# A change to a kernel

A Trainium2 kernel in raw Bass. Each change is traced through the code before it is run; then its result is given, and at the end why.

## The inputs

From the reference program:

~~~python
D_MODEL = 1024
BATCH = 1
SEQ = 256
DEPTH = 2
DEC_BATCH = 1
DEC_SEQ = 256
PAST_LEN = 128
GRID_W = 64
Q_BLOCK = 128
ROPE_THETA = 10000.0
EPS = 1e-6
N_HEADS_A = 8
N_KV_HEADS_A = 2
HEAD_DIM_A = 64
N_HEADS_B = 8
QK_NOPE_DIM = 64
QK_ROPE_DIM = 32
V_DIM_B = 64
Q_LORA = 256
KV_LORA = 128
WIDTH_A = N_HEADS_A * HEAD_DIM_A
WIDTH_B = N_HEADS_B * V_DIM_B
D_MIX = WIDTH_A + WIDTH_B
KV_WIDTH_A = N_KV_HEADS_A * HEAD_DIM_A
D_IN = WIDTH_A + 2 * KV_WIDTH_A + Q_LORA + KV_LORA + QK_ROPE_DIM
D_FF = 2816
CONV_W = 3
N_MOD = 6
kernel_name = "hybrid_gqa_mla_convffn_encoder"
_drawn_inputs = setup_inputs
def setup_inputs(seed: int = 0) -> dict:
    key = jax.random.key(seed)
    ks = jax.random.split(key, 24)
    f32 = jnp.float32
    def nrm(k, shape, scale):
        return jax.random.normal(k, shape, f32) * scale
    def gain(k, shape):
        return 1.0 + 0.02 * jax.random.normal(k, shape, f32)
    return {
        "x_prompt": nrm(ks[0], (BATCH, SEQ, D_MODEL), 1.0),
        "x_sample": nrm(ks[1], (DEC_BATCH, DEC_SEQ, D_MODEL), 1.0),
        "c_prompt": nrm(ks[2], (BATCH, D_MODEL), 1.0),
        "c_sample": nrm(ks[3], (DEC_BATCH, D_MODEL), 1.0),
        "w_ada": nrm(ks[4], (DEPTH, D_MODEL, N_MOD * D_MODEL), 0.02),
        "b_ada": nrm(ks[5], (DEPTH, N_MOD * D_MODEL), 0.01),
        "g_attn": gain(ks[6], (DEPTH, D_MODEL)),
        "w_in": nrm(ks[7], (DEPTH, D_MODEL, D_IN), D_MODEL ** -0.5),
        "g_q_a": gain(ks[8], (DEPTH, HEAD_DIM_A)),
        "g_k_a": gain(ks[9], (DEPTH, HEAD_DIM_A)),
        "g_cq": gain(ks[10], (DEPTH, Q_LORA)),
        "w_uq": nrm(ks[11], (DEPTH, Q_LORA, N_HEADS_B * (QK_NOPE_DIM + QK_ROPE_DIM)), Q_LORA ** -0.5),
        "g_ckv": gain(ks[12], (DEPTH, KV_LORA)),
        "w_ukv": nrm(ks[13], (DEPTH, KV_LORA, N_HEADS_B * (QK_NOPE_DIM + V_DIM_B)), KV_LORA ** -0.5),
        "g_out_a": gain(ks[14], (DEPTH, WIDTH_A)),
        "g_out_b": gain(ks[15], (DEPTH, WIDTH_B)),
        "w_o": nrm(ks[16], (DEPTH, D_MIX, D_MODEL), D_MIX ** -0.5),
        "g_ffn": gain(ks[17], (DEPTH, D_MODEL)),
        "w_up": nrm(ks[18], (DEPTH, D_MODEL, 2 * D_FF), D_MODEL ** -0.5),
        "conv_w": nrm(ks[19], (DEPTH, CONV_W, 2 * D_FF), CONV_W ** -0.5),
        "conv_b": nrm(ks[20], (DEPTH, 2 * D_FF), 0.01),
        "w_down": nrm(ks[21], (DEPTH, D_FF, D_MODEL), D_FF ** -0.5),
        "g_final": gain(ks[22], (D_MODEL,)),
    }
def setup_inputs(seed=0):
    import zlib
    import numpy as np
    out = dict(_drawn_inputs(seed))
    spreads = {}
    factors = {'g_attn': 8.0,
     'g_q_a': 8.0,
     'g_k_a': 8.0,
     'g_cq': 8.0,
     'g_ckv': 6.842,
     'g_out_a': 7.082,
     'g_out_b': 7.209,
     'g_ffn': 5.532,
     'conv_b': 8.0,
     'g_final': 2.821}
    for name, (base, spread) in spreads.items():
        noise = np.random.default_rng([zlib.crc32(name.encode()), seed]).standard_normal(out[name].shape)
        drawn = base * np.exp(spread * noise) if base else spread * noise
        out[name] = __import__('jax').numpy.asarray(drawn.astype(out[name].dtype))
    for name, factor in factors.items():
        out[name] = (out[name] * factor).astype(out[name].dtype)
    return out
~~~

## The kernel

This version passes the check below. Parts that the changes do not touch are left out, as marked.

~~~python
from contextlib import ExitStack
import concourse.bass as bass
import numpy as np
from concourse import mybir
F32 = mybir.dt.float32
F32R = mybir.dt.float32r
ALU = mybir.AluOpType
ACT = mybir.ActivationFunctionType
AX_X = mybir.AxisListType.X
P = 128
D_MODEL = 1024
DEPTH = 2
SEQ = 256
NSEQ = 2
T = NSEQ * SEQ
TT = T // P
KD = D_MODEL // P
# ... lines 18 to 30 left out
N_MOD = 6
# ... lines 32 to 38 left out
CHUNKS = [(C_Q, HEADS * HD, 2), (C_CQ, Q_LORA + KV_LORA + ROT, 2), (C_K, 2 * KV_HEADS * HD, 4)]
S_CHUNK = [0, KD // 2, KD]
LAT_BANK = (2, 3, 2)
SLOT = 1024
RING = 4
GROUPS = [8, 8, 6]
S_IN = 0
S_UQ = S_IN + 10
S_UKV = S_UQ + 2
S_WO = S_UKV + 1
# ... lines 49 to 55 left out
SLOTS = _at
# ... lines 57 to 63 left out
PC_CW = PC_BADA + N_MOD * KD
PC_CB = PC_CW + 3 * 2 * FT
NPC = PC_CB + 2 * FT
SHIFT_A, SCALE_A, GATE_A, SHIFT_F, SCALE_F, GATE_F = range(N_MOD)
PAIRS = [("a", s, (p, p + 4)) for s in range(NSEQ) for p in range(4)]
PAIRS += [("b", s, (h, h + 1)) for s in range(NSEQ) for h in range(0, HEADS, 2)]
NP = len(PAIRS)
NA = NP // 2
def pair_tile(j):
# ... lines 73 to 102 stand in the diff
ADA_TAKES = {key: n for key, _, n in ADA_PLAN}
ADA_SLOT_AT = [0] * KD + [at for _, at, n in ADA_PLAN for _ in range(n)]
N_ADA = KD * len(ORDER)
assert len(ADA_SLOT_AT) == N_ADA, len(ADA_SLOT_AT)
AHEAD = 2 * RING
def behind(k):
    at = ADA_SLOT_AT[k - ADA_RING]
    if k < KD + ADA_RING:
        return RING + k - KD
    attention = at - at % SLOTS + S_WO - 1
    return min(at + AHEAD, attention + RING + 1) if at <= attention else at + AHEAD
ADA_BEHIND = [behind(k) for k in range(KD, N_ADA)]
# ... lines 115 to 117 left out
    use = {}
    def take(key, bank):
        use[key] = (bank, count[bank])
# ... lines 121 to 154 left out
def encoder_kernel(nc, x_t, x_rows, c_t, c_rows, w_slots, shift_slots, ada_slots, params, g_qk, g_fin, tables, q_table, ident_d, y_t):
    ctx = ExitStack()
    with ctx:
        base = [16512]
        def sem(name):
            return ctx.enter_context(nc.semaphore(name))
# ... lines 161 to 176 left out
        ada_raw = put("ada_raw", [P, 4, SLOT])
        c_all = put("c_all", [P, NSEQ, SLOT])
        ada_prod = put("ada_prod", [P, SLOT])
# ... lines 180 to 187 left out
        cact = put("cact", [P, KD, NSEQ])
# ... lines 189 to 192 left out
        ident = put("ident", [P, P])
# ... lines 194 to 203 left out
        rinv = put("rinv", [P, NP, 4])
        va = put("va", [P, TT, KV_HEADS, HD])
        tq = put("tq", [P, SEQ])
        scale1 = put("scale1", [P, KD])
# ... lines 208 to 221 left out
        prob = put("prob", [P, 2, 4, SEQ], at=at_att)
        prob_t = put("prob_t", [P, 2, 2, 2, SEQ], at=at_att + 8192)
        q_t = put("q_t", [P, 2, SEQ], at=at_att + 16384)
        ka_t = put("ka_t", [P, T], at=at_att + 18432)
        ssq_b = put("ssq_b", [P, T], at=at_att + 18432)
# ... lines 227 to 229 left out
        shift0 = put("shift0", [P, KD, SLOT], at=at_act)
        xn = put("xn", [P, 4, T], at=at_o)
        sq_x = put("sq_x", [P, 2, T], at=at_o + 10240)
        junk = put("junk", [P, 512], at=at_o)
        x_tok = put("x_tok", [P, TT, D_MODEL], at=at_proj)
        c_row = put("c_row", [P, D_MODEL], at=at_h)[0:NSEQ, :]
# ... lines 236 to 241 stand in the diff
        ps = ctx.enter_context(nc.psum_tensor("ps", [P, 8, 512], F32))
        def qk_stat(r, h0, nh):
# ... lines 244 to 274 left out
        hi_done = sem("hi_done")
        split_done = sem("split_done")
# ... lines 277 to 282 stand in the diff
        full = [sem(f"bank_full{b}") for b in range(8)]
        free = [sem(f"bank_free{b}") for b in range(8)]
# ... lines 285 to 306 left out
        qt_ready = sem("qt_ready")
# ... lines 308 to 311 left out
        s_full = sem("s_full")
        pt_full = sem("pt_full")
# ... lines 314 to 322 stand in the diff
        group_root = sem("group_root")
        on_ready = sem("on_ready")
# ... lines 325 to 338 left out
        def n_use(L, key):
            return USE[L][key][1]
        def wait_full(eng, L, key, plus=0):
            eng.wait_ge(full[bank(key)], n_use(L, key) + 1 + plus)
        def wait_free(eng, L, key, plus=0):
            n = n_use(L, key) + plus
            if type(n) is not int or n > 0:
                eng.wait_ge(free[bank(key)], n)
        def event(e):
            if e < KD // 2:
                return e, slice(0, T), ga_hi[:, e, :], ga_lo[:, e, :]
            s, p = divmod(e - KD // 2, KD // 2)
# ... lines 351 to 357 stand in the diff
        N_LOADS = 1
# ... lines 359 to 366 stand in the diff
                sp.dma_start(w_raw[:, j, :], w_slots[n]).then_inc(raw_landed[j], 16)
            def load_shift(k):
                sp.dma_start(shift0[:, k, :], shift_slots[k]).then_inc(shift0_landed[k], 16)
            def load_x(q):
                sp.dma_start(x[:, 2 * q:2 * q + 2, :], x_t[:, 2 * q:2 * q + 2, :]).then_inc(x_landed[q], 16)
            def load_rows(t):
                sp.dma_start(x_tok[:, t, :], x_rows[:, t, :]).then_inc(rows_landed[t], 16)
            sp.dma_start(cact[:], c_t).then_inc(c_landed, 16)
            sp.dma_start(c_row, c_rows).then_inc(c_landed, 16)
            sp.dma_start(ident[:], ident_d).then_inc(ident_landed, 16)
            load_ada(0, 0)
            sp.dma_start(par[:, 0, 0:PC_FIRST], params[:, 0, 0:PC_FIRST]).then_inc(par_first_landed, 16)
# ... lines 379 to 403 left out
            sp.dma_start(gqk[:], g_qk).then_inc(tables_landed, 16)
            sp.dma_start(tab[:], tables).then_inc(tables_landed, 16)
            sp.dma_start(tq[:], q_table).then_inc(q_table_landed, 16)
            load_x(3)
            load_shift(7)
            sp.dma_start(par[:, 0, PC_FIRST:], params[:, 0, PC_FIRST:]).then_inc(par_landed, 16)
            sp.dma_start(par[:, 1, :], params[:, 1, :]).then_inc(par_landed, 16)
            sp.dma_start(gfin[:], g_fin).then_inc(loaded, 16)
# ... lines 412 to 417 left out
            for s, k0, k1 in stores:
                c = slice(s * SEQ, (s + 1) * SEQ)
                sp.wait_ge(y_done, KD * s + k1)
                sp.dma_start(y_t[:, k0:k1, c], x[:, k0:k1, c]).then_inc(stored, 16)
            sp.wait_ge(stored, 16 * len(stores))
        @block.gpsimd
        def _(pool):
# ... lines 425 to 450 left out
            def head_tables(L):
# ... lines 452 to 457 left out
                for w in range(2):
                    g = gqk[:, L, w:w + 1, :]
                    nc.gpsimd.tensor_tensor(cg(L)[:, w], cos_a, g.broadcast_to([P, 2, HD]), ALU.mult)
                    for f in range(2):
                        nc.gpsimd.tensor_tensor(quarter(sg_t(L)[:, w], f), quarter(sin_a, f),
                                                quarter(g, 1 - f).broadcast_to([P, 2, 2, HD // 4]), ALU.mult)
                nc.gpsimd.drain()
                pool.sem_inc(tables_ready, 1)
            for L in range(DEPTH):
                if L == 0:
                    for n in range(RING):
                        lo_slot(n, n)
                    head_tables(0)
# ... lines 471 to 483 stand in the diff
                    total = (ssum if group == "a" else ssq_b)[:, c]
                    pool.wait_ge(o_done, NP * L + j + 1)
                    if k % 4 == 0:
                        nc.gpsimd.tensor_tensor(total, o_t[:, k, c], o_t[:, k, c], ALU.mult)
                    else:
                        nc.gpsimd.tensor_tensor(o_sq[:, 0, :], o_t[:, k, c], o_t[:, k, c], ALU.mult)
                        nc.gpsimd.drain()
                        nc.gpsimd.tensor_tensor(total, total, o_sq[:, 0, :], ALU.add)
# ... lines 492 to 499 stand in the diff
                        n = L * SLOTS + S_WO + 1 + (i - 2) // 4
                        lo_quarter(n % RING, n, (i - 2) % 4)
                lo_slots(L * SLOTS + S_WO + 4, L * SLOTS + SLOTS)
        @block.tensor
        def _(pe):
            mm = nc.tensor.matmul
            pe.sem_inc(slot_free, RING - 1)
            def slot(L, s):
                pe.wait_ge(split_done, L * SLOTS + s + 1)
                return (L * SLOTS + s) % RING
            def product(out, stat, mov, first, last, release=0):
                hh = mm(out, stat[0], mov[0], start=first, stop=False)
# ... lines 512 to 545 left out
            def out_part(L, m, ks, release=0):
# ... lines 547 to 550 left out
                for k in ks:
                    last_event = k if k < KD // 2 else k + KD // 2
                    pe.wait_ge(ot_ready, N_EVENTS * L + last_event + 1)
# ... lines 554 to 620 left out
            for L in range(DEPTH):
                if L == 0:
# ... lines 623 to 627 left out
                    pe.wait_ge(c_rows_ready, NSEQ)
                def part(c, j, k, t, out, first, last, release=0):
                    _, width, n = CHUNKS[c]
# ... lines 631 to 722 left out
                def expand_keys(p):
                    j = (L * SLOTS + S_UKV) % RING
# ... lines 725 to 727 left out
                            [r[:, j, p * P:p * P + P] for r in (w_hi, w_lo)], [latent(r, 2) for r in range(2)],
                            True, True).then_inc(full[bank(key)], 1)
                def fill(j):
                    _, s, heads = PAIRS[j]
                    pe.wait_ge(qt_ready, NA * L + j)
                    if j == 0:
                        key = ("uq", QT_BANK)
                        pe.wait_ge(free[QT_BANK], n_use(L, key) + 1)
                    for q in range(2):
                        last = nc.tensor.transpose(ps[:, QT_BANK, q * P:q * P + P],
                                                   proj[:, 2 * s + q, C_Q + heads[0] * P:C_Q + heads[0] * P + P], ident[:])
                    last.then_inc(qt_full, 1)
                def scores(j):
                    group, s, heads = PAIRS[j]
                    c = slice(s * SEQ, (s + 1) * SEQ)
                    if group == "a":
                        pe.wait_ge(qt_ready, NA * L + j + 1)
                    if j == 0:
                        pe.wait_ge(ka_ready, L + 1)
                        for b, key in enumerate((("kv", 0), "krt")):
                            pe.wait_ge(free[b], n_use(L, key) + 1)
                    elif j == 1:
                        pe.wait_ge(ct_ready, 3 * L + 3)
                    else:
                        pe.wait_ge(exp_ready, 4 * (NP * L + j - 1))
                    if j == NA:
                        pe.wait_ge(krt_ready, L + 1)
                    for q in range(2):
                        if group == "a":
                            parts = [(q_t[:, j % 2, q * P:q * P + P], ka_t[:, c])]
                        else:
                            p, at = heads[0] // 2, s * SEQ + q * P
                            parts = [(qn[:, p, at:at + P], kn[:, p, c]), (qr[:, p, at:at + P], kr_t[:, c])]
                        for n, (st, mv) in enumerate(parts):
                            for u in range(2):
                                r = slice(64 * u, 64 * u + 64)
                                last = mm(ps[:, S_BANK[j % 2] + u, q * SEQ:(q + 1) * SEQ], st[r], mv[r], start=n == 0,
                                          stop=n == len(parts) - 1)
                    last.then_inc(s_full, 1)
                def prob_transposes(j):
                    if j == 0:
# ... lines 769 to 780 stand in the diff
                                if j == 0 and u + q + k == 0:
                                    last.then_inc(slot_free, 1)
                    last.then_inc(pt_full, 1)
                def outputs(j):
                    group, s, heads = PAIRS[j]
                    if j == 0:
                        pe.wait_ge(va_ready, 2 * L + 2)
                        pe.wait_ge(free[O_BANK], n_use(L, ("key", 3)) + 1)
                    pe.wait_ge(o_done, NP * L + j)
                    pe.wait_ge(pt_ready, NP * L + j + 1)
                    for k in range(2):
                        for u in range(2):
                            v = va[:, 2 * s + k, u, :] if group == "a" else vb[:, 2 * s + k, heads[u], :]
                            last = mm(ps[64 * u:64 * u + 64, O_BANK, 0:SEQ], v, prob_t[:, j % 2, u, k, :],
                                      start=(k == 0), stop=(k == 1))
                    last.then_inc(o_full, 1)
                def group_sums(n):
# ... lines 798 to 812 stand in the diff
                for i in range(NP + 3):
                    if i + 1 < NA:
                        fill(i + 1)
                    if i < NP:
                        scores(i)
                    if i == 0:
                        expand_values(2)
                        expand_values(3)
                        expand_keys(0)
                    if i == 1:
                        expand_keys(1)
# ... lines 824 to 829 stand in the diff
                        prob_transposes(i - 2)
                    if 0 <= i - 3:
                        outputs(i - 3) if i < NP + 2 else None
                    if i == NA + 3:
                        group_sums(0)
                    if i == NP - 1:
                        group_sums(1)
                out_part(L, 0, (2, 3))
                outputs(NP - 1)
                out_part(L, 1, range(KD // 2))
                group_sums(2)
                for m in range(2, TAIL):
# ... lines 842 to 845 left out
                for g, n in enumerate(GROUPS):
# ... lines 847 to 876 left out
                    with pe.Fori(peeled, n // 2) as it:
                        for e in range(2):
                            for half in range(2):
                                key = ("up", g, e, half)
                                pe.wait_ge(split_done, 4 * it + (L * SLOTS + S_UP[g] + 2 * e + half + 1))
# ... lines 882 to 898 left out
        def _(act):
# ... lines 900 to 909 left out
            def make_h(n, s, k0, k1):
# ... lines 911 to 913 left out
                if k0 == 0:
                    act.wait_ge(mod_ready, max(ADA_NUMBER[(L, sc)], ADA_NUMBER[(L, sh)]) + 1)
# ... lines 916 to 950 left out
            def hi_slot(j, n, landed):
                act.wait_ge(slot_free, n + 1)
                act.wait_ge(raw_landed[j], landed)
                nc.scalar.copy(w_hi[:, j, :], w_raw[:, j, :]).then_inc(hi_done, 1)
# ... lines 955 to 958 left out
            def group_roots(L, n):
                act.wait_ge(group_sum, 3 * L + n + 1)
                A(sum_view(n), sum_view(n), ACT.Sqrt, bias=eps[:], scale=1.0 / 512).then_inc(group_root, 1)
            def output_hi(L, e):
                k, c, hi, _ = event(e)
                act.wait_ge(on_ready, N_EVENTS * L + e + 1)
                nc.scalar.copy(hi, o_t[:, k, c]).then_inc(on_hi_ready, 1)
            act.wait_ge(c_landed, 32)
            A(c_row, c_row, ACT.Silu).then_inc(row_ready, 1)
            A(cact[:], cact[:], ACT.Silu).then_inc(c_ready, 1)
# ... lines 969 to 1004 left out
            for L in range(DEPTH):
                for s in range(4 if L > 0 else 5, 7):
                    split_hi(L, s)
                def root_of_heads(b):
                    _, h0, nh = QK_BLOCKS[b]
# ... lines 1010 to 1043 left out
                def take_nope(p):
                    key = ("uq", p)
                    wait_full(act, L, key)
                    A(qn[:, p, :], ps[:, bank(key), :], ACT.Identity, scale=QK_B ** -0.5).then_inc(free[bank(key)], 1)
# ... lines 1048 to 1059 left out
                act.sem_inc(free[bank("kat")], 1)
# ... lines 1061 to 1064 left out
                act.sem_inc(free[bank("krt")], 1)
                act.sem_inc(krt_ready, 1)
                split_hi(L, S_WO + 1)
                def take_values(t):
                    key = ("val", t)
                    wait_full(act, L, key)
                    nc.scalar.copy(vb[:, t].rearrange("p h d -> p (h d)"), ps[:, bank(key), :]).then_inc(free[bank(key)], 1)
                def take_transposes(j):
# ... lines 1073 to 1075 left out
                    nc.scalar.copy(prob_t[:, j % 2, :, :, :],
# ... lines 1077 to 1080 left out
                for i in range(NP + 2):
# ... lines 1082 to 1084 left out
                        take_transposes(i - 2)
                    if i < NP:
                        act.wait_ge(max_ready, NP * L + i + 1)
# ... lines 1088 to 1093 stand in the diff
                        split_hi(L, S_WO + 3)
                    if i == NA + 4:
                        group_roots(L, 0)
                    if NA + 5 <= i < NA + 9:
                        output_hi(L, i - NA - 5)
                    if i == NP:
                        prepare(ACT.Sqrt)
                        group_roots(L, 1)
                for e in range(KD // 2, KD):
                    output_hi(L, e)
                group_roots(L, 2)
                for e in range(KD, N_EVENTS):
                    output_hi(L, e)
                for e in range(N_UPD - 4):
                    square(2 * L + 1, e)
                    if e < TAIL:
                        split_hi(L, S_WO + 4 + e)
                norm(2 * L + 1, L, S_WO + KD)
                split_hi(L, S_UP[0] + 4)
                prepare(ACT.Silu)
                for g, n in enumerate(GROUPS):
                    first = sum(GROUPS[:g])
                    with act.Fori(0, n // 2) as it:
                        for e in range(2):
                            tile = L * FT + first + e
                            for half in range(2):
                                ft = 2 * it + (half * FT + first + e)
                                key = ("up", g, e, half)
                                act.wait_ge(full[bank(key)], it + (n_use(L, key) + 1))
# ... lines 1123 to 1128 left out
                            nc.scalar.copy(a_hi[:, bass.ds(2 * it + e, 1), :], af[:, e:e + 1, :]).then_inc(a_hi_ready, 1)
# ... lines 1130 to 1132 left out
                    if g < len(GROUPS) - 1:
                        with act.Fori(0, KD // 4) as it:
                            for e in range(4):
                                n0 = L * SLOTS + S_DOWN[g] + 5 + e
# ... lines 1137 to 1144 left out
                        norm(2 * L + 2, L, S_DOWN[g] + KD)
        @block.vector
# ... lines 1147 to 1159 stand in the diff
                V.drain()
                if s == NSEQ - 1:
                    dve.sem_inc(ada_used, 1)
                    if j == KD - 1:
                        finish(L, v, mod[:, L, v, :, :])
# ... lines 1165 to 1174 stand in the diff
                    V.tensor_copy(ps[:, 6 + s, :], c_all[:, s, 512 * half:512 * half + 512])
                V.drain()
                c_half[0] = half
            def ada_half_slot(n, q):
                L, v = ORDER[n]
# ... lines 1180 to 1186 stand in the diff
                                               in0=ada_raw[:, q % 4, 512 * t:512 * t + 512], scalar=1.0,
                                               in1=ps[:, 6 + s, :], op0=ALU.mult, op1=ALU.mult,
                                               accum_out=part[:, half, 2 * (q % 4) + t, s:s + 1])
                    V.drain()
                dve.sem_inc(ada_used, 1)
                if q == KD - 1:
                    V.tensor_tensor(mod[:, L, v, :, :], part[:, 0], part[:, 1], ALU.add)
                    V.drain()
                    finish(L, v, mod[:, L, v, :, :])
            def finish(L, v, total):
                m = mod[:, L, v, :, :]
                bias = par[:, L, PC_BADA + v * KD:PC_BADA + (v + 1) * KD]
                V.tensor_tensor(m, total, bias.rearrange("p (k o) -> p k o", o=1).broadcast_to([P, KD, NSEQ]), ALU.add)
                V.drain()
                if v in (SCALE_A, SCALE_F):
                    g0 = PC_GATTN if v == SCALE_A else PC_GFFN
                    V.tensor_scalar(m, m, 1.0, None, ALU.add)
                    V.drain()
                    V.tensor_tensor(m, m, par[:, L, g0:g0 + KD].rearrange("p (k o) -> p k o", o=1).broadcast_to(
                        [P, KD, NSEQ]), ALU.mult)
                    V.drain()
                dve.sem_inc(mod_ready, 1)
# ... lines 1209 to 1211 left out
            def scaled(n, s, k):
# ... lines 1213 to 1216 left out
                V.scalar_tensor_tensor(out=xn[:, k % 4, c], in0=x[:, k, c],
                                       scalar=mod[:, L, (SCALE_A, SCALE_F)[half], k, s:s + 1],
                                       in1=ps[:, 6 + s, 0:SEQ], op0=ALU.mult, op1=ALU.mult).then_inc(xn_ready, 1)
            def residual(n, s, k):
# ... lines 1221 to 1223 left out
                V.scalar_tensor_tensor(out=h_lo[:, k, c], in0=xn[:, k % 4, c],
                                       scalar=mod[:, L, (SHIFT_A, SHIFT_F)[half], k, s:s + 1],
                                       in1=h_hi[:, k, c].bitcast(F32), op0=ALU.add, op1=ALU.subtract).then_inc(h_ready, 1)
# ... lines 1227 to 1278 left out
            def final(s, k0, k1):
                c = slice(s * SEQ, (s + 1) * SEQ)
                if k0 == 0:
                    dve.wait_ge(roots_full, 4 * DEPTH + s + 1)
                    dve.wait_ge(loaded, 16 * N_LOADS)
                for k in range(k0, k1):
                    V.scalar_tensor_tensor(out=x[:, k, c], in0=x[:, k, c], scalar=gfin[:, k:k + 1], in1=ps[:, 6 + s, 0:SEQ],
                                           op0=ALU.mult, op1=ALU.mult).then_inc(y_done, 1)
# ... lines 1287 to 1290 left out
            def output_scaled(L, e):
                k, c, _, _ = event(e)
                V.scalar_tensor_tensor(out=o_t[:, k, c], in0=o_t[:, k, c], scalar=par[:, L, PC_GOUT + k:PC_GOUT + k + 1],
                                       in1=sum_view(e // (KD // 2)), op0=ALU.mult, op1=ALU.mult).then_inc(on_ready, 1)
            def output_lo(L, e):
                k, c, hi, lo = event(e)
                dve.wait_ge(on_hi_ready, N_EVENTS * L + e + 1)
# ... lines 1298 to 1307 left out
            def update_half(L, key, m, v, s):
# ... lines 1309 to 1313 left out
                dve.sem_inc(free[bank(key)], 1)
                dve.sem_inc(x_upd, 1)
            def update_x(L, key, k, v, plus=0, done=True):
# ... lines 1317 to 1326 left out
                dve.sem_inc(free[bank(key)], 1)
                if done:
                    dve.sem_inc(x_upd, 1)
            dve.sem_inc(ada_used, 4)
            def scale_sum(k, s):
                if s == 0:
                    dve.wait_ge(ada_landed[k % 4], 16 * (k // 4 + 1))
# ... lines 1334 to 1338 left out
                if s == NSEQ - 1:
                    dve.sem_inc(ada_used, 1)
# ... lines 1341 to 1360 left out
            for k in range(KD):
                if k % 2 == 0:
                    dve.wait_ge(x_landed[k // 2], 16)
                for s in range(NSEQ):
                    c = slice(s * SEQ, (s + 1) * SEQ)
                    V.scalar_tensor_tensor(out=xn[:, k % 4, c], in0=x[:, k, c], scalar=mod[:, 0, SCALE_A, k, s:s + 1],
                                           in1=ps[:, 6 + s, 0:SEQ], op0=ALU.mult, op1=ALU.mult).then_inc(xn_ready, 1)
# ... lines 1368 to 1377 left out
            dve.sem_inc(mod_ready, 1)
            dve.wait_ge(par_landed, 32)
            for L in range(DEPTH):
                dve.wait_ge(tables_ready, L + 1)
                def latent_lo(i):
# ... lines 1383 to 1387 left out
                    dve.sem_inc(free[LAT_BANK[i]], 1)
# ... lines 1389 to 1432 left out
                for t in range(TT):
                    dve.sem_inc(free[t], 1)
# ... lines 1435 to 1445 left out
                for e in range(2):
                    for f in range(2):
                        V.tensor_tensor(rot_view(kr_tmp[:, e::2, :], f), rot_view(kr[:, e::2, :], 1 - f),
                                        rot_view(sin_b[:, e:e + 1, :], f).broadcast_to([P, 2, 2, ROT // 4]), ALU.mult)
                for e in range(2):
                    V.tensor_tensor(kr_cos[:, e::2, :], kr[:, e::2, :], cos_b[:, e:e + 1, :].broadcast_to([P, 2, ROT]),
                                    ALU.mult)
                V.drain()
                for t in range(TT):
# ... lines 1455 to 1466 stand in the diff
                def halves(ap):
                    return ap.rearrange("p (s t) -> p s t", s=NSEQ)
                for p in range(HEADS // 2):
                    key = ("uq", HEADS // 2 + p)
                    wait_full(dve, L, key)
                    V.tensor_tensor(halves(qr[:, p, :]), halves(ps[:, bank(key), :]),
# ... lines 1473 to 1479 stand in the diff
                        dve.wait_ge(s_full, NP * L + j - 1)
                    V.tensor_copy(q_t[:, j % 2, :], ps[:, QT_BANK, 0:SEQ])
                    V.drain()
                    dve.sem_inc(qt_ready, 1)
                def maxima(j):
                    b = S_BANK[j % 2]
                    dve.wait_ge(s_full, NP * L + j + 1)
                    V.tensor_reduce(out=nmx[:, j, :], in_=ps[:, b:b + 2, :].rearrange("p u (q k) -> p (u q) k", q=2),
                                    op=ALU.max, axis=AX_X, negate=True).then_inc(max_ready, 1)
                def take_values(t):
# ... lines 1490 to 1493 left out
                    dve.sem_inc(free[bank(key)], 1)
                def take_keys(p):
# ... lines 1496 to 1499 left out
                    dve.sem_inc(free[bank(key)], 1)
                def scale_rows(j):
# ... lines 1502 to 1511 stand in the diff
                    o = ps[:, O_BANK, 0:SEQ]
                    dve.wait_ge(o_full, NP * L + j + 1)
                    V.tensor_copy(o_t[:, k, c], o)
                    V.drain()
                    dve.sem_inc(o_done, 1)
                    if j == NP - 1:
                        V.tensor_tensor(o_sq[:, 1, :], o_t[:, k, c], o_t[:, k, c], ALU.mult).then_inc(last_sq, 1)
                take_fill(0)
                for i in range(NP + 1):
                    if i + 1 < NA:
                        take_fill(i + 1)
                    if i < NP:
                        maxima(i)
                    if i == 0:
                        take_values(3)
                        take_keys(0)
                    if i == 1:
                        take_keys(1)
                    if i >= 1:
                        scale_rows(i - 1)
                    if i == 1:
# ... lines 1533 to 1544 stand in the diff
                        output_scaled(L, 1)
                    if i == NA + 6:
                        output_lo(L, 0)
                        output_scaled(L, 2)
                    if i == NA + 7:
# ... lines 1550 to 1570 left out
                for g, n in enumerate(GROUPS):
                    first = sum(GROUPS[:g])
                    def tile(i, quad):
                        e = i % 2
                        at = 4 * quad + (first + i)
                        for half in range(2):
# ... lines 1577 to 1587 left out
                            dve.sem_inc(free[b], 1)
# ... lines 1589 to 1597 left out
                    for i in range(n):
                        tile(i % 4, i // 4)
                        ada_at(L, ("up", g, i))
# ... lines 1601 to 1603 left out
                    if g < len(GROUPS) - 1:
                        for m in range(KD):
# ... lines 1606 to 1612 stand in the diff
        q = d // 4
        t = np.arange(SEQ)
        pos = np.stack([t // GRID_W, t % GRID_W], -1).astype(np.float32)
        inv = np.float32(THETA) ** (-np.arange(q, dtype=np.float32) / np.float32(q))
        ang = (pos[:, :, None] * inv).astype(np.float32)
        c, s = np.cos(ang), np.sin(ang)
        cos = np.stack([c, c], 2).reshape(2, P, d).transpose(1, 0, 2).reshape(P, 2 * d)
        sin = np.stack([-s, s], 2).reshape(2, P, d).transpose(1, 0, 2).reshape(P, 2 * d)
        out.append(np.stack([cos, sin], 1))
    return np.ascontiguousarray(np.concatenate(out, -1), np.float32)
def _query_table():
    t = _tables().reshape(P, 2, -1)[:, :, 2 * HD:].reshape(P, 2, 2, ROT)
# ... lines 1625 to 1628 left out
def _pack(inp):
    f = {k: np.asarray(v) for k, v in inp.items()}
    xs = np.concatenate([f["x_prompt"].reshape(SEQ, D_MODEL), f["x_sample"].reshape(SEQ, D_MODEL)], 0)
    x_t = xs.T.reshape(KD, P, T).transpose(1, 0, 2)
    cs = np.concatenate([f["c_prompt"], f["c_sample"]], 0)
    c_t = cs.reshape(NSEQ, KD, P).transpose(2, 1, 0)
    x_rows = xs.reshape(TT, P, D_MODEL).transpose(1, 0, 2)
    first = f["w_ada"][0].reshape(KD, P, N_MOD, KD, P).transpose(2, 3, 1, 0, 4).reshape(N_MOD, KD, P, SLOT)
    ada = f["w_ada"].reshape(DEPTH, D_MODEL, N_MOD, KD, P).transpose(0, 2, 3, 4, 1)
    shift = first[SHIFT_A]
    ada = ada[[L for L, _ in ORDER], [v for _, v in ORDER]]
    halved = ada.reshape(-1, KD // 2, 2, P, 2, SLOT // 2).transpose(0, 4, 1, 3, 2, 5).copy()
# ... lines 1641 to 1647 stand in the diff
    order = []
    base_cq = wa + 2 * kva
    order += list(range(base_cq, base_cq + Q_LORA + KV_LORA + ROT))
    for p in range(4):
        for g in range(2):
            order += list(range((p + 4 * g) * HD, (p + 4 * g + 1) * HD))
    order += list(range(wa, wa + 2 * kva))
    w_in = w_in[:, :, order]
    for c, (col, width, n) in enumerate(CHUNKS):
        v = w_in[:, :, col:col + width].reshape(DEPTH, KD // n, n, P, width).transpose(0, 1, 3, 2, 4)
        at = S_IN + S_CHUNK[c]
# ... lines 1659 to 1703 left out
~~~

## The check

Each version is built for the chip and then run in the instruction-level simulator with its race detector on. The run must end, and the outputs must be finite and agree with the reference within bounds. A version can fail by a data race, a semaphore race, a deadlock, NaN or inf, wrong values, a read of memory that it has not written, or a refusal by the build. The simulator fills memory that was never written with NaN and refuses most reads of bytes that still belong to an earlier tile. The race detector takes semaphore waits and drains, with what follows from them, as order. Queue order serves between TensorE's matmuls and transposes, except in the row-tile case below; on another engine it does not order a compute instruction's write after an earlier compute instruction's read, whatever the distance. It also counts as data races, when nothing orders them, two engines on one PSUM bank and 32-partition quadrant, reads included; two matmuls from different row tiles of one tiling mode into one bank and quadrant; and two Pool instructions in which different Q7 cores both read or both write the same 16 partitions, the cores being counted from each operand's start partition. A wait on an engine's compute instruction covers its earlier compute instructions. Most reads of SBUF or PSUM bytes last written under another tensor's name are refused, padding included.

## Change 1, to the kernel above

~~~diff
--- before.py
+++ after.py
@@ -73,30 +73,40 @@
     group, _, heads = PAIRS[j]
     return heads[0] if group == "a" else KD // 2 + heads[0] // 2
 N_EVENTS = 3 * KD // 2
-SUM_BANK = (6, 6, 4)
+SUM_BANK, SUM_AT = (6, 7, 4), (0, SEQ, 0)
 S_BANK, PT_BANK, QT_BANK, O_BANK = (0, 2), 4, 6, 7
 QK_BLOCKS = [(0, 0, 8), (1, 8, 2)]
-ORDER = [(0, SCALE_A), (0, GATE_A), (0, SHIFT_F), (0, SCALE_F), (0, GATE_F),
+ORDER = [(0, SCALE_A), (0, SCALE_F), (0, GATE_A), (0, SHIFT_F), (0, GATE_F),
          (1, SHIFT_A), (1, SCALE_A), (1, GATE_A), (1, SCALE_F), (1, SHIFT_F), (1, GATE_F)]
-ADA_NUMBER = {v: n for n, v in enumerate(ORDER)}
+READY = [(0, SCALE_A), (0, GATE_A), (0, SHIFT_F), (0, SCALE_F)] + ORDER[4:]
+ADA_NUMBER = {v: n for n, v in enumerate(READY)}
 ADA_RING = 4
+STREAMED = (2, 3)
+N_PE = KD * len(STREAMED)
+STREAM_ENDS = [4 * a + 7 for a in range(len(STREAMED))]
+DVE_SLOTS = [(n, j) for n in range(len(ORDER)) if n not in STREAMED for j in range(KD)]
+K_PE = KD + KD // 2
+def stream(n, j):
+    if n in STREAMED:
+        return K_PE + KD * STREAMED.index(n) + j
+    i = DVE_SLOTS.index((n, j))
+    return i if i < K_PE else i + N_PE
 PC_FIRST = PC_BADA + 2 * KD
-HALVED = (4, 5, 6, 7, 8, 10)
+HALVED = (4, 5, 6, 7, 8, 9, 10)
 def ada_half(n, q):
     return (n + q // 4) % 2
 TAIL = KD - 4
 N_UPD = TAIL + 2 * (KD - TAIL)
 def ada_plan():
-    plan = [(("in", 1), 6, 2), (("in", 2), S_UQ, 2)]
-    plan += [(("unit", i), S_WO - 1, 1) for i in range(NP)]
+    plan = [(("in", 1), 6, 2), (("in", 2), S_UQ, 1), (("in", 3), S_UQ, 1)]
+    plan += [(("stream", i), S_WO - 1, 1) for i in range(N_PE)]
     plan += [(("wo", m), S_WO + m, 1) for m in range(TAIL)]
-    ups = [[1] * 8, [1, 2, 1, 2, 1, 2, 1, 1], [2, 2, 1, 1, 1, 0]]
+    ups = [[1, 2, 1, 2, 1, 2, 1, 2], [2, 2, 1, 2, 1, 2, 1, 2], [2, 2, 2, 2, 1, 0]]
     downs = [[0, 1, 1, 1, 1, 1, 1, 1], [0, 1, 1, 1, 1, 1, 1, 1], [0] * 8]
     for g in range(len(GROUPS)):
         plan += [(("up", g, i), S_UP[g] + 2 * i, n) for i, n in enumerate(ups[g])]
         plan += [(("down", g, m), S_DOWN[g] + m, n) for m, n in enumerate(downs[g])]
     plan = [((0,) + key, at, n) for key, at, n in plan]
-    plan += [((1, "unit", i), SLOTS + S_WO - 1, 1) for i in (7, 8, 9, 10, 11, 13, 14, 15)]
     plan += [((1, "up", 0, i), SLOTS + S_UP[0] + 2 * i, 1) for i in range(GROUPS[0])]
     return plan
 ADA_PLAN = ada_plan()
@@ -236,6 +246,13 @@
         sq_qk = put("sq_qk", [P, TT, HEADS * HD], at=at_o)
         rope_tmp = put("rope_tmp", [P, TT, HEADS * HD], at=at_o + 8192)
         sq_k = proj[:, :, C_V:C_V + P]
+        c_pad = ada_prod[:, 0:KD * 32].rearrange("p (k c) -> p k c", k=KD)
+        sel = scale1[:, 0:NSEQ]
+        def part_sb(h):
+            at = KD * 32 + h % 3 * SEQ
+            return ada_prod[:, at:at + SEQ]
+        def stream_sums(a):
+            return ps[:, O_BANK, SEQ + a * KD * NSEQ:SEQ + (a + 1) * KD * NSEQ]
         u_sb = put("u_sb", [P, 2, 2, T], at=at_proj)
         sil = put("sil", [P, 2, T], at=at_proj + 8192)
         af = put("af", [P, 2, T], at=at_proj + 12288)
@@ -277,6 +294,11 @@
         slot_free = sem("slot_free")
         ada_landed = [sem(f"ada_landed{j}") for j in range(4)]
         ada_used = sem("ada_used")
+        ada_streamed = sem("ada_streamed")
+        c_padded = sem("c_padded")
+        part_full = sem("part_full")
+        part_taken = sem("part_taken")
+        stream_full = sem("stream_full")
         mod_ready = sem("mod_ready")
         c_ready = sem("c_ready")
         c_rows_ready = sem("c_rows_ready")
@@ -314,9 +336,7 @@
         o_full = sem("o_full")
         o_done = sem("o_done")
         pt_ready = sem("pt_ready")
-        rin_ready = sem("rin_ready")
-        first_scaled = sem("first_scaled")
-        second_scaled = sem("second_scaled")
+        rows_scaled = sem("rows_scaled")
         o_summed = sem("o_summed")
         last_sq = sem("last_sq")
         group_sum = sem("group_sum")
@@ -351,7 +371,7 @@
             c = slice(s * SEQ, (s + 1) * SEQ)
             return KD // 2 + p, c, h_hi[:, p, c], h_lo[:, p, c]
         def sum_view(n):
-            return ps[:, SUM_BANK[n], 0:T if n == 0 else SEQ]
+            return ps[:, SUM_BANK[n], SUM_AT[n]:SUM_AT[n] + (T if n == 0 else SEQ)]
         def rot_view(ap, f):
             return ap.rearrange("p t (s f d) -> p t s f d", s=2, f=2)[:, :, :, f, :]
         block = ctx.enter_context(nc.Block())
@@ -359,8 +379,13 @@
         @block.sync
         def _(sp):
             def load_ada(n_vec, kt):
-                sp.wait_ge(ada_used, 8 * n_vec + kt + 1)
-                sp.dma_start(ada_raw[:, kt % 4, :], ada_slots[8 * n_vec + kt]).then_inc(ada_landed[kt % 4], 16)
+                k = KD * n_vec + kt
+                before = k - ADA_RING
+                if K_PE <= before < K_PE + N_PE:
+                    sp.wait_ge(ada_streamed, before - K_PE + 1)
+                else:
+                    sp.wait_ge(ada_used, ADA_RING + before + 1 - (N_PE if before >= K_PE else 0))
+                sp.dma_start(ada_raw[:, kt % 4, :], ada_slots[k]).then_inc(ada_landed[kt % 4], 16)
             def load_slot(n):
                 j = n % RING
                 sp.wait_ge(raw_free, n + 1)
@@ -471,13 +496,6 @@
                 lo_slots(L * SLOTS + (RING if L == 0 else 0), L * SLOTS + S_WO + 1)
                 if L + 1 < DEPTH:
                     head_tables(L + 1)
-                def scale_rows(j):
-                    pool.wait_ge(rin_ready, NP * L + j + 1)
-                    for c in (2, 3):
-                        nc.gpsimd.tensor_scalar(prob[:, j % 2, c, :], prob[:, j % 2, c, :], rinv[:, j, c:c + 1], None,
-                                                ALU.mult)
-                    nc.gpsimd.drain()
-                    pool.sem_inc(second_scaled, 1)
                 def add_squares(j):
                     group, s, _ = PAIRS[j]
                     k, c = pair_tile(j), slice(s * SEQ, (s + 1) * SEQ)
@@ -492,8 +510,6 @@
                     nc.gpsimd.drain()
                     pool.sem_inc(o_summed, 1)
                 for i in range(NP + 1):
-                    if i < NP:
-                        scale_rows(i)
                     if i >= 2:
                         add_squares(i - 2)
                     if 2 <= i < 14:
@@ -769,12 +785,9 @@
                         for p in (1, 2):
                             pe.wait_ge(free[bank(("key", p))], n_use(L, ("key", p)) + 1)
                     pe.wait_ge(pt_ready, NP * L + j)
+                    pe.wait_ge(rows_scaled, NP * L + j + 1)
                     for u in range(2):
-                        if u == 1:
-                            pe.wait_ge(second_scaled, NP * L + j + 1)
                         for q in range(2):
-                            if u == 0:
-                                pe.wait_ge(first_scaled, 2 * (NP * L + j) + q + 1)
                             for k in range(2):
                                 last = nc.tensor.transpose(ps[:, PT_BANK + u, k * SEQ + q * P:k * SEQ + q * P + P],
                                                            prob[:, j % 2, 2 * u + q, k * P:k * P + P], ident[:])
@@ -798,15 +811,35 @@
                     pe.wait_ge(o_summed, (NP - 1) * L + (NA, NA + 4, NP - 1)[n])
                     if n == 0:
                         pe.wait_ge(qt_ready, NA * (L + 1))
+                        pe.wait_ge(part_taken, 4 * len(STREAMED))
                         total = ssum[:]
                     else:
-                        pe.wait_ge(on_ready, N_EVENTS * L + KD // 2)
+                        pe.wait_ge(mod_ready, 3)
                         total = ssq_b[:, (n - 1) * SEQ:n * SEQ]
                     last = mm(sum_view(n), ones[:], total, start=True, stop=n < 2)
                     if n == 2:
                         pe.wait_ge(last_sq, L + 1)
                         last = mm(sum_view(n), ones[:], o_sq[:, 1, :], start=False, stop=True)
                     last.then_inc(group_sum, 1)
+                def stream_products(h):
+                    if h == 0:
+                        pe.wait_ge(c_padded, 1)
+                    pe.wait_ge(part_taken, h)
+                    for r in range(2):
+                        k = K_PE + 2 * h + r
+                        pe.wait_ge(ada_landed[k % 4], 16 * (k // 4 + 1))
+                        for g in range(4):
+                            last = mm(ps[32 * g:32 * g + 32, QT_BANK, SEQ:2 * SEQ], c_pad[:, 4 * r + g, :],
+                                      ada_raw[:, k % 4, g * SEQ:(g + 1) * SEQ], start=r == 0, stop=r == 1)
+                        last.then_inc(ada_streamed, 1)
+                    pe.sem_inc(part_full, 1)
+                def stream_select(h):
+                    pe.wait_ge(part_taken, h + 1)
+                    for f in range(2):
+                        at = h % 4 * 2 * NSEQ + f * NSEQ
+                        last = mm(stream_sums(h // 4)[:, at:at + NSEQ], part_sb(h)[:, f * P:f * P + P], sel, start=True,
+                                  stop=True)
+                    last.then_inc(stream_full, 1)
                 expand_values(0)
                 fill(0)
                 expand_values(1)
@@ -824,6 +857,12 @@
                         expand_keys(2)
                     if i == 2:
                         expand_keys(3)
+                    if L == 0 and 0 <= i - 3 < 4 * len(STREAMED):
+                        if i == 3:
+                            pe.wait_ge(free[O_BANK], n_use(L, ("key", 3)) + 1)
+                        stream_select(i - 3)
+                    if L == 0 and 0 <= i - 1 < 4 * len(STREAMED):
+                        stream_products(i - 1)
                     if i == NP + 1:
                         out_part(L, 0, (0, 1))
                     if 0 <= i - 2 < NP:
@@ -1088,6 +1127,11 @@
                         for c in range(4):
                             A(prob[:, i % 2, c, :], ps[:, S_BANK[i % 2] + c // 2, (c % 2) * SEQ:(c % 2 + 1) * SEQ],
                               ACT.Exp, bias=nmx[:, i, c:c + 1], accum_out=rsum[:, i, c:c + 1]).then_inc(exp_ready, 1)
+                    if L == 0 and 0 <= i - 1 < 4 * len(STREAMED):
+                        act.wait_ge(part_full, i)
+                        if i - 1 >= 3:
+                            act.wait_ge(stream_full, i - 3)
+                        nc.scalar.copy(part_sb(i - 1), ps[:, QT_BANK, SEQ:2 * SEQ]).then_inc(part_taken, 1)
                     if i == 4:
                         split_hi(L, S_WO + 2)
                     if i == 8:
@@ -1147,13 +1191,16 @@
         def _(dve):
             V = nc.vector
             taken = [KD]
+            def landed(n, j):
+                dve.wait_ge(ada_landed[j % 4], 16 * (stream(n, j) // 4 + 1))
             def ada_at(L, key):
                 for _ in range(ADA_TAKES.get((L,) + key, 0)):
-                    (ada_half_slot if taken[0] // KD in HALVED else ada_slot)(taken[0] // KD, taken[0] % KD)
+                    n, j = DVE_SLOTS[taken[0]]
+                    (ada_half_slot if n in HALVED else ada_slot)(n, j)
                     taken[0] += 1
             def ada_part(n, j, s):
                 if s == 0:
-                    dve.wait_ge(ada_landed[j % 4], 16 * (2 * n + j // 4 + 1))
+                    landed(n, j)
                 L, v = ORDER[n]
                 V.scalar_tensor_tensor(out=ada_prod[:], in0=ada_raw[:, j % 4, :], scalar=1.0, in1=c_all[:, s, :],
                                        op0=ALU.mult, op1=ALU.mult, accum_out=mod[:, L, v, j, s:s + 1])
@@ -1165,10 +1212,6 @@
             def ada_slot(n, j):
                 for s in range(NSEQ):
                     ada_part(n, j, s)
-            def ada_step(L, i, s):
-                if ADA_TAKES.get((L, "unit", i), 0):
-                    ada_part(taken[0] // KD, taken[0] % KD, s)
-                    taken[0] += s
             c_half = [None]
             def silu_to_psum(half):
                 for s in range(NSEQ):
@@ -1180,7 +1223,7 @@
                 half = ada_half(n, q)
                 if c_half[0] != half:
                     silu_to_psum(half)
-                dve.wait_ge(ada_landed[q % 4], 16 * (2 * n + q // 4 + 1))
+                landed(n, q)
                 for t in range(2):
                     for s in range(NSEQ):
                         V.scalar_tensor_tensor(out=ada_prod[:, 512 * s:512 * s + 512],
@@ -1455,12 +1498,14 @@
                     dve.sem_inc(free[4 + t], 1)
                 four = [r[:].rearrange("p t (o d) -> p t o d", o=1).broadcast_to([P, TT, 4, ROT]) for r in (kr_cos, kr_tmp)]
                 V.tensor_tensor(kr_pad[:], four[0], four[1], ALU.add).then_inc(kr_ready, 1)
+                ada_at(L, ("in", 2))
                 for i in range(2):
                     latent_lo(i)
                 rotate(1)
                 scale_heads(1)
                 for b in range(2):
                     dve.sem_inc(free[b], 1)
+                ada_at(L, ("in", 3))
                 latent_lo(2)
                 if L == 0:
                     dve.wait_ge(q_table_landed, 16)
@@ -1473,7 +1518,18 @@
                                     tq[:].rearrange("p (o t) -> p o t", o=1).broadcast_to([P, NSEQ, SEQ]), ALU.mult)
                     V.drain()
                     dve.sem_inc(free[bank(key)], 1)
-                ada_at(L, ("in", 2))
+                def pad_c():
+                    V.memset(c_pad, 0.0)
+                    V.tensor_reduce(out=sel, in_=ident[:].rearrange("p (j c) -> p c j", j=4)[:, 0:NSEQ, :], op=ALU.add,
+                                    axis=AX_X)
+                    V.drain()
+                    V.tensor_copy(c_pad[:, :, 0:NSEQ], cact[:])
+                    V.drain()
+                    dve.sem_inc(c_padded, 1)
+                def take_stream(a):
+                    dve.wait_ge(stream_full, 4 * (a + 1))
+                    L, v = ORDER[STREAMED[a]]
+                    finish(L, v, stream_sums(a).rearrange("p (k s) -> p k s", s=NSEQ))
                 def take_fill(j):
                     dve.wait_ge(qt_full, NA * L + j + 1)
                     if j >= 2:
@@ -1502,10 +1558,9 @@
                     dve.wait_ge(exp_ready, 4 * (NP * L + j + 1))
                     V.reciprocal(rinv[:, j, :], rsum[:, j, :])
                     V.drain()
-                    dve.sem_inc(rin_ready, 1)
-                    for c in range(2):
-                        V.tensor_scalar(prob[:, j % 2, c, :], prob[:, j % 2, c, :], rinv[:, j, c:c + 1], None,
-                                        ALU.mult).then_inc(first_scaled, 1)
+                    V.tensor_tensor(prob[:, j % 2], prob[:, j % 2],
+                                    rinv[:, j, :].rearrange("p (c o) -> p c o", o=1).broadcast_to([P, 4, SEQ]),
+                                    ALU.mult).then_inc(rows_scaled, 1)
                 def take_outputs(j):
                     _, s, _ = PAIRS[j]
                     k, c = pair_tile(j), slice(s * SEQ, (s + 1) * SEQ)
@@ -1533,12 +1588,12 @@
                         take_keys(2)
                     if i == 2:
                         take_keys(3)
-                    if i < NP:
-                        ada_step(L, i, 0)
                     if i >= 3:
                         take_outputs(i - 3)
-                    if i < NP:
-                        ada_step(L, i, 1)
+                    if L == 0 and i in (0,):
+                        pad_c()
+                    if L == 0 and i in STREAM_ENDS:
+                        take_stream(STREAM_ENDS.index(i))
                     if i == NA + 5:
                         group_inverse(L, 0)
                         output_scaled(L, 0)
@@ -1606,7 +1661,7 @@
                             update_x(L, ("down", g, m), m, GATE_F, done=False)
                             ada_at(L, ("down", g, m))
                 norm(2 * L + 2, lambda m: ("down", len(GROUPS) - 1, m), lambda i: ("down_half", i), GATE_F, lambda m: None)
-            assert taken[0] == N_ADA, taken
+            assert taken[0] == len(DVE_SLOTS), taken
 def _tables():
     out = []
     for d in (HD, ROT):
@@ -1641,7 +1696,12 @@
     for n in HALVED:
         for q in range(KD):
             ada[n, q] = halved[n, ada_half(n, q), q % 4].reshape(P, SLOT)
-    ada = ada.reshape(-1, P, SLOT).copy()
+    by_rows = f["w_ada"].reshape(DEPTH, 2, 4, P, N_MOD, 4, SEQ).transpose(0, 4, 5, 1, 3, 2, 6)
+    by_rows = by_rows.reshape(DEPTH, N_MOD, KD, P, SLOT)
+    for n in STREAMED:
+        ada[n] = by_rows[ORDER[n]]
+    order = sorted(((stream(n, j), n, j) for n in range(len(ORDER)) for j in range(KD)))
+    ada = np.stack([ada[n, j] for _, n, j in order])
     slots = np.zeros((DEPTH, SLOTS, P, SLOT), np.float32)
     w_in = f["w_in"]
     wa, kva = HEADS * HD, KV_HEADS * HD
~~~

### Trace

1. Hunks in order.
- Constants: `SUM_BANK` becomes (6, 7, 4) with `SUM_AT`. `ORDER`, `READY`, `STREAMED`, `K_PE`, `DVE_SLOTS`, `HALVED` and the plan change.
- Buffers: `c_pad` and `part_sb` are views of `ada_prod`, `sel` is a view of `scale1`, and `stream_sums` lies in bank 7, columns 256 up.
- Semaphores: `ada_streamed`, `c_padded`, `part_full`, `part_taken`, `stream_full`, `rows_scaled` come in. `rin_ready`, `first_scaled`, `second_scaled` go.
- SP: `load_ada` waits on `ada_streamed` or `ada_used`.
- Pool: `scale_rows` is removed.
- PE: one `rows_scaled` wait, new waits in `group_sums`, and new `stream_products` and `stream_select`.
- ACT: a copy of bank 6, columns 256:512, into `part_sb`.
- DVE: `landed`, the moved `ada_at` calls, `pad_c`, `take_stream`, one `tensor_tensor` over all four prob blocks, no `ada_step`.
- `_pack`: row-major streamed slots, sorted by `stream`.

2. Counts. The plan holds 4 (in) + 16 (stream) + 4 (wo) + 12 + 13 + 9 (ups) + 14 (downs) + 8 (layer 1) = 80, and with KD = 8 that is 88 = `N_ADA`. DVE takes 8 + 4 + 4 + 34 + 14 + 8 = 72, and `len(DVE_SLOTS)` = 9 * 8 = 72. Both asserts hold.

3. Ring. DVE index 0..11 maps to slots 0..11, PE owns 12..27, and DVE index 12 maps to 28. For k = 16, `before` = 12 waits `ada_streamed` >= 1. For k = 32, `before` = 28 waits `ada_used` >= 4 + 29 - 16 = 17, which is the initial 4 plus 13 uses, the use of slot 28 included. Residues: j % 4 matches k % 4, since the base 12 is a multiple of 4. These agree.

4. Arithmetic of the stream. `by_rows` gives slot 2*cb + r, partition p, column g*256 + c, from weight row 512r + 128g + p. `c_pad[:, 4 * r + g, :]` is the matching c tile. Column tile g writes partitions 32g..32g+31, of which rows 32g and 32g+1 carry the two sequences. `sel` is 1 where p % 32 == s, so the select adds the four groups. `at = h % 4 * 4 + 2f` is tile 2h + f. The values are right, and a K=128, M=32 fp32 matmul at output partitions 0/32/64/96 is a legal column tile.

5. Scratch bytes. `part_sb(h)` covers columns 256 + 256*(h % 3), at most 1024, which fits `SLOT`. ACT reuses a third only after `stream_full` >= h - 2, and `part_full` covers earlier products. DVE's own ada writes to `ada_prod` resume at "wo", after `take_stream(1)`. `pad_c` reads `cact` and `ident`, and `c_padded` closes the first PE read.

6. Prob scaling. The removed per-half waits become `rows_scaled`. DVE holds `exp_ready` 4(j+1), the drain separates `reciprocal` from the multiply, and PE waits `rows_scaled` j+1 before both halves. Ordered.

7. Bank 6, first question: can PE's `stream_products` write it while DVE still reads the fill? The products write `ps[32 * g:32 * g + 32, QT_BANK, SEQ:2 * SEQ]`, and DVE reads `V.tensor_copy(q_t[:, j % 2, :], ps[:, QT_BANK, 0:SEQ])`. The columns are disjoint, but bank and quadrants are the same. Take i = 4. PE issues `fill(5)`, then `scores(4)`, which waits `qt_ready` >= 5 (fills 0..4 copied) and `exp_ready` >= 12. Then `stream_select(1)` waits `part_taken` >= 2. `stream_products(3)` waits `part_taken` >= 3 and `ada_landed`. DVE's copy of fill 5 is announced by `qt_ready` >= 6, for which nothing on PE waits before the products. `part_taken` 3 comes from ACT's iteration 3, whose `max_ready` 4 comes from DVE's iteration 3, while `take_fill(5)` is in DVE's iteration 4. Nothing orders the pair.

8. Bank 6, second question: does the next fill wait for ACT's copy? Take the first trips. At i = 1 PE runs `stream_products(0)` and raises `part_full` to 1. `i - 2` is negative, so no transposes follow, and `i == NP + 1` is false. At i = 2 the first PE work is `fill(3)`, whose only wait is `pe.wait_ge(qt_ready, NA * L + j)`, that is 3. DVE reaches `qt_ready` 3 in `take_fill(2)`, its iteration 1, before `maxima(1)`. ACT's `nc.scalar.copy(part_sb(0), ps[:, QT_BANK, SEQ:2 * SEQ])` comes after its exponentials of pair 1, which need `max_ready` 2, posted later by `maxima(1)`. So `fill(3)` may write bank 6 before, during or after the ACT read. PE's `part_taken` >= 1 wait comes only later, in `stream_products(1)`.

9. This also puts ACT's read of part 0 beside DVE's read of fill 3 in bank 6: `take_fill(3)` waits `qt_full` 4 and `s_full` 2, neither of which follows from ACT's copy. The Trainium skill's PSUM page says two engines on one bank and quadrant collide even at disjoint columns, reads against reads included, so the column split at SEQ gives no protection.

10. Bank 7. `stream_select` writes columns 256 up, while `take_outputs` reads `ps[:, O_BANK, 0:SEQ]`. At i = 5 PE has issued `outputs(1)` at the end of i = 4. Before `stream_select(2)` it waits `qt_ready` >= 6, `exp_ready` >= 16 and `part_taken` >= 3. DVE's `take_outputs(1)` is in its iteration 4 after `take_fill(5)`, and its mark `o_done` >= 2 is awaited on PE only in `outputs(2)`, after the select. A second unordered bank pair.

11. `group_sums(1)` writes bank 7 columns 256:512 over the stream sums. `mod_ready` >= 3 covers the first stream only, but `o_summed` >= 12 needs `o_done` 12, which DVE gives at i = 14, after `take_stream(1)` at i = 11. That closes. `group_sums(0)` waits `part_taken` 8, so bank 6 is free by then.

12. `c_half`: n = 9 ends in half (9 + 1) % 2 = 0 and n = 10 begins in half 0, so the printed test `c_half[0] != half` would skip the refill in layer 1, after attention has overwritten banks 6 and 7. A reset may stand in the omitted lines, so this stays an open wrong-values risk. It would strike much later than steps 7 to 10.

13. Deadlock. `stream_products(0)` needs slots 12 and 13, loaded after DVE uses 8 and 9 in the "in" steps, and `c_padded` from DVE's iteration 0. ACT's `stream_full` lags by three, and PE supplies it from i = 3. No cycle shows in the printed lines.

14. Weighing. The missing orders in bank 6 arise from layer 0, i = 1 to 2, on every schedule as far as waits go: PE fill against ACT copy, ACT copy against DVE copy, PE products against DVE copy. Bank 7 follows, then the possible stale c half. The forecast is a data race, a PSUM bank conflict in `QT_BANK` during layer 0 attention.

Verdict before the run: it fails with a data race (chance of passing: 6 in 100).

### Result

The version failed with a data race.

~~~text
PsumBankConflict: PSUM bank conflict (core 0): DVE READ(ps) and the earlier PE WRITE(ps) both use PSUM bank 6, partitions 0-31, and nothing orders them: the earlier instruction is PE instruction #492 and engine DVE is only synchronized with PE instructions through #481.
Prior Instruction I-1801 :  PE Matmult wait:S[ada_landed0]>=64 out=[dt.float32@ps_set+3328:[[4096, 32], [1, 256]]] in=[dt.float32@ada_raw_57_set:[[4096, 128], [1, 256]], dt.float32@ada_prod_59_set:[[1024, 128], [1, 32]]] start_tensor_calc=True stop_tensor_calc=False tile_size=(128, 32) tile_position=(0, 0) 
Current Instruction I-8719 : DVE TensorCopy wait:S[s_full]>=1 out=[dt.float32@q_t_99_set:[[512, 128], [1, 256]]] in=[dt.float32@ps_set+3072:[[4096, 128], [1, 256]]] 
~~~

## Trying a fix

Step 7: the message's pair is `stream_products(0)` (k = 12, `ada_landed0` >= 64) against `take_fill(2)` (`s_full` >= 1) in bank 6. Steps 8 to 10 need orders too, as do `take_stream` and `group_sums(1)` in bank 7, and undrained `part_full`; step 12's `c_half` stays an open risk.

~~~diff
--- before.py
+++ after.py
@@ -74,5 +74,5 @@
     return heads[0] if group == "a" else KD // 2 + heads[0] // 2
 N_EVENTS = 3 * KD // 2
-SUM_BANK, SUM_AT = (6, 7, 4), (0, SEQ, 0)
+SUM_BANK = (6, 6, 4)
 S_BANK, PT_BANK, QT_BANK, O_BANK = (0, 2), 4, 6, 7
 QK_BLOCKS = [(0, 0, 8), (1, 8, 2)]
@@ -297,5 +297,4 @@
         ada_streamed = sem("ada_streamed")
         c_padded = sem("c_padded")
-        part_full = sem("part_full")
         part_taken = sem("part_taken")
         stream_full = sem("stream_full")
@@ -372,5 +371,5 @@
             return KD // 2 + p, c, h_hi[:, p, c], h_lo[:, p, c]
         def sum_view(n):
-            return ps[:, SUM_BANK[n], SUM_AT[n]:SUM_AT[n] + (T if n == 0 else SEQ)]
+            return ps[:, SUM_BANK[n], 0:T if n == 0 else SEQ]
         def rot_view(ap, f):
             return ap.rearrange("p t (s f d) -> p t s f d", s=2, f=2)[:, :, :, f, :]
@@ -747,4 +746,6 @@
                     _, s, heads = PAIRS[j]
                     pe.wait_ge(qt_ready, NA * L + j)
+                    if L == 0 and j >= 3:
+                        pe.wait_ge(part_taken, j - 2)
                     if j == 0:
                         key = ("uq", QT_BANK)
@@ -815,5 +816,5 @@
                         total = ssum[:]
                     else:
-                        pe.wait_ge(mod_ready, 3)
+                        pe.wait_ge(on_ready, N_EVENTS * L + KD // 2)
                         total = ssq_b[:, (n - 1) * SEQ:n * SEQ]
                     last = mm(sum_view(n), ones[:], total, start=True, stop=n < 2)
@@ -826,4 +827,5 @@
                         pe.wait_ge(c_padded, 1)
                     pe.wait_ge(part_taken, h)
+                    pe.wait_ge(qt_ready, min(h + 3, NA))
                     for r in range(2):
                         k = K_PE + 2 * h + r
@@ -833,7 +835,7 @@
                                       ada_raw[:, k % 4, g * SEQ:(g + 1) * SEQ], start=r == 0, stop=r == 1)
                         last.then_inc(ada_streamed, 1)
-                    pe.sem_inc(part_full, 1)
                 def stream_select(h):
                     pe.wait_ge(part_taken, h + 1)
+                    pe.wait_ge(o_done, h)
                     for f in range(2):
                         at = h % 4 * 2 * NSEQ + f * NSEQ
@@ -1129,5 +1131,5 @@
                               ACT.Exp, bias=nmx[:, i, c:c + 1], accum_out=rsum[:, i, c:c + 1]).then_inc(exp_ready, 1)
                     if L == 0 and 0 <= i - 1 < 4 * len(STREAMED):
-                        act.wait_ge(part_full, i)
+                        act.wait_ge(ada_streamed, 2 * i)
                         if i - 1 >= 3:
                             act.wait_ge(stream_full, i - 3)
@@ -1423,4 +1425,5 @@
             for L in range(DEPTH):
                 dve.wait_ge(tables_ready, L + 1)
+                c_half[0] = None
                 def latent_lo(i):
                     dve.wait_ge(ct_hi_ready, 3 * L + i + 1)
@@ -1569,4 +1572,6 @@
                     V.tensor_copy(o_t[:, k, c], o)
                     V.drain()
+                    if L == 0 and j + 3 in STREAM_ENDS:
+                        take_stream(STREAM_ENDS.index(j + 3))
                     dve.sem_inc(o_done, 1)
                     if j == NP - 1:
@@ -1593,6 +1598,4 @@
                     if L == 0 and i in (0,):
                         pad_c()
-                    if L == 0 and i in STREAM_ENDS:
-                        take_stream(STREAM_ENDS.index(i))
                     if i == NA + 5:
                         group_inverse(L, 0)
~~~

Fills, products and both reads of bank 6 now alternate through `qt_ready` and `part_taken`; `o_done` covers every DVE read of bank 7, stream sums included. Each new wait names work of an earlier iteration or of an earlier point in the same one, so no cycle shows. The sums return to bank 6 behind `on_ready`. What remains are unseen users of `scale1`, `cact` and the load order on SP, and values of the new layout, which the first fault may have hidden. Chance of passing: 73 in 100.

The patched version passed the check.

The run confirms the patch as a whole, in the simulator only, not on a chip. The new waits order the accesses themselves, so it cures the fault. It gives up `group_sums(1)` in bank 7, so that sum waits for `on_ready` again. No hunk was tested alone, and `c_half[0] = None` guesses at left-out lines. "`o_done` covers every DVE read of bank 7" is too wide: `take_keys(3)` is covered by `free[O_BANK]`.

## Why change 1 failed

The rule that decides is the Trainium skill's PSUM page: exclusion goes by bank and quadrant, so disjoint columns do not help. In the earlier kernel only the fills used bank 6 at this point, chained by `qt_full` and `qt_ready`.

On a chip. It can be harmed: the page gives a collision error and wrong data for overlapping accesses. Not run.

The trace in hindsight. The trace's forecast was right. Step 7 decided it, with trip h = 3 against `take_fill(5)`; the run reported the same missing wait at h = 0, which step 14 places at i = 1 to 2.

Step 5 is false in "`part_full` covers earlier products". `pe.sem_inc(part_full, 1)` is a bare increment with no drain before it, and by the PSUM skill page such a trailing increment does not signal that the matmuls have completed. In the patched version ACT waits on `ada_streamed`, which the matmuls themselves raise.

Step 11 is false in "covers the first stream only". By `READY`, `SCALE_A`, `GATE_A` and `SHIFT_F` are counts 1 to 3, so 3 covers both streams. Its "That closes" also misses that `group_sums(1)` follows `outputs(12)` in bank 7 with no wait for `o_done` 13.

Step 10's bank 7 fault is real by the code. The patched version makes `stream_select(h)` wait `o_done` >= h, and `SUM_BANK` returns to (6, 6, 4).

Step 12 rested on left-out lines and stayed open. The failing run reported a fault in layer 0, before that point, and the patched version resets `c_half` in each layer, so neither run settles it.

To carry over. When a change puts new work into unused columns of a PSUM bank, list every engine's reads and writes of that bank, whatever their columns, and find an order between every two accesses by different engines that share a 32-partition quadrant, from the first trip on.
